# A change to a kernel

A Trainium2 kernel in Tile. Each change is traced through the code before it is run; then its result is given, and at the end why.

## The inputs

From the reference program:

~~~python
D_MODEL = 2048
BATCH = 1
SEQ = 512
DEPTH = 1
DEC_BATCH = 1
DEC_SEQ = 64
PAST_LEN = 512
CHUNK = 64
N_HEADS = 8
HEAD_DIM = 128
ATTN_W = N_HEADS * HEAD_DIM
CONV_GROUPS = 8
CONV_CH = D_MODEL - ATTN_W
CONV_WIDTH = 3
IN_COLS = 3 * ATTN_W + 3 * CONV_CH
D_FF = ((8 * D_MODEL + 3 * 256 - 1) // (3 * 256)) * 256
QBLOCK = 128
EPS = 1e-6
kernel_name = "stick_breaking_shortconv_hybrid_stream_step"
_drawn_inputs = setup_inputs
def setup_inputs(seed: int = 0) -> dict:
    key = jax.random.key(seed)
    ks = jax.random.split(key, 20)
    f32 = jnp.float32
    nrm = lambda k, shape, s: jax.random.normal(k, shape, f32) * s
    return {
        "x_prompt": nrm(ks[0], (BATCH, SEQ, D_MODEL), 1.0),
        "x_sample": nrm(ks[1], (DEC_BATCH, DEC_SEQ, D_MODEL), 1.0),
        "cache_k": nrm(ks[2], (DEPTH, DEC_BATCH, PAST_LEN, N_HEADS, HEAD_DIM), 1.0),
        "cache_v": nrm(ks[3], (DEPTH, DEC_BATCH, PAST_LEN, N_HEADS, HEAD_DIM), 1.0),
        "state_conv": nrm(ks[4], (DEPTH, DEC_BATCH, CONV_WIDTH - 1, CONV_CH), 1.0),
        "g_norm1": 1.0 + nrm(ks[5], (DEPTH, D_MODEL), 0.01),
        "w_in": nrm(ks[6], (DEPTH, D_MODEL, IN_COLS), D_MODEL ** -0.5),
        "g_q": 1.0 + nrm(ks[7], (DEPTH, HEAD_DIM), 0.01),
        "g_k": 1.0 + nrm(ks[8], (DEPTH, HEAD_DIM), 0.01),
        "conv_w": nrm(ks[9], (DEPTH, CONV_WIDTH, CONV_CH), CONV_WIDTH ** -0.5),
        "g_attn_out": 1.0 + nrm(ks[10], (DEPTH, ATTN_W), 0.01),
        "g_conv_out": 1.0 + nrm(ks[11], (DEPTH, CONV_CH), 0.01),
        "w_out": nrm(ks[12], (DEPTH, D_MODEL, D_MODEL), D_MODEL ** -0.5),
        "g_norm2": 1.0 + nrm(ks[13], (DEPTH, D_MODEL), 0.01),
        "w_gate": nrm(ks[14], (DEPTH, D_MODEL, D_FF), D_MODEL ** -0.5),
        "w_up": nrm(ks[15], (DEPTH, D_MODEL, D_FF), D_MODEL ** -0.5),
        "w_down": nrm(ks[16], (DEPTH, D_FF, D_MODEL), D_FF ** -0.5),
    }
def setup_inputs(seed=0):
    import zlib
    import numpy as np
    out = dict(_drawn_inputs(seed))
    spreads = {}
    factors = {'g_norm1': 3.739,
     'g_q': 8.0,
     'g_k': 5.404,
     'g_attn_out': 47.129,
     'g_conv_out': 43.536,
     'g_norm2': 31.593,
     'state_conv': 3.977}
    for name, (base, spread) in spreads.items():
        noise = np.random.default_rng([zlib.crc32(name.encode()), seed]).standard_normal(out[name].shape)
        drawn = base * np.exp(spread * noise) if base else spread * noise
        out[name] = __import__('jax').numpy.asarray(drawn.astype(out[name].dtype))
    for name, factor in factors.items():
        out[name] = (out[name] * factor).astype(out[name].dtype)
    return out
~~~

## The kernel

This version passes the check below. Parts that the changes do not touch are left out, as marked.

~~~python
import heapq
import math
from contextlib import ExitStack
import concourse.bass as bass
import concourse.tile as tile
from concourse import mybir
from concourse.masks import make_identity
from concourse._compat import with_exitstack
F32 = mybir.dt.float32
F32R = mybir.dt.float32r
AF = mybir.ActivationFunctionType
ALU = mybir.AluOpType
PSUM = bass.MemoryType.PSUM
P = 128
TP = 512
TS = 64
T = TP + TS
HALF = T // 2
HALVES = ((0, HALF), (HALF, T))
BK = 32
D = 2048
KD = D // P
NH = 8
AW = NH * P
NG = 8
CW = NG * P
FF = 5632
NFF = FF // P
CH = 4
EPS = 1e-6
NEG = -1.0e30
QB = TP // P
NP = KD // 2
NFP = NFF // 2
DC = D // 256
SLOTS = 7
FORMS = 7
DOWN = (
# ... lines 39 to 44 left out
HEADS_A = (
# ... lines 46 to 49 left out
NA = len(HEADS_A)
def down_calls():
    done, calls, gone = [0] * DC, [], 0
    for d, a, b in DOWN:
        assert done[d] == a and b <= gone + SLOTS
        done[d] = b
        calls.append([p + SLOTS for p in range(gone, min(done)) if p + SLOTS < NFP])
        gone = min(done)
    assert gone == NFP
    return calls
class Pipeline:
    def __init__(self):
        self.now, self.seq, self.heap = 0, 0, []
    def spawn(self, gen, delay=0):
        self.seq += 1
        heapq.heappush(self.heap, (self.now + delay, self.seq, gen))
    def run_due(self):
        while self.heap and self.heap[0][0] <= self.now:
            gen = heapq.heappop(self.heap)[2]
            try:
                self.spawn(gen, next(gen))
            except StopIteration:
                pass
    def tick(self):
        self.now += 1
        self.run_due()
    def flush(self):
        while self.heap:
            self.now = max(self.now, self.heap[0][0])
            self.run_due()
# ... lines 80 to 86 left out
):
# ... lines 88 to 92 left out
    yp, ys = y_prompt[0], y_sample[0]
# ... lines 94 to 96 left out
    const = ctx.enter_context(tc.tile_pool(name="const", bufs=1, side="left"))
    wpool = ctx.enter_context(tc.tile_pool(name="wpool", bufs=2, side="left"))
    rpool = ctx.enter_context(tc.tile_pool(name="rpool", bufs=1, side="left"))
    tmp = tc.alloc_tile_pool(name="tmpa", bufs=2, side="left")
    rpad = ctx.enter_context(tc.tile_pool(name="rpad", bufs=1, side="right"))
    rpad.tile([P, 56], F32, name="rpad_t")
    ypool = tc.alloc_tile_pool(name="ypool", bufs=1, reuse_waits="tile", side="right")
    tpool = tc.alloc_tile_pool(name="tpool", bufs=1, reuse_waits="tile", side="right")
    xpool = tc.alloc_tile_pool(name="xpool", bufs=1, side="right")
    lpool = tc.alloc_tile_pool(name="lpool", bufs=1, reuse_waits="tile", side="left")
# ... lines 107 to 112 left out
    ps_pj = ctx.enter_context(tc.tile_pool(name="ps_pj", bufs=3, space=PSUM))
    ps_z = tc.alloc_tile_pool(name="ps_z", bufs=1, space=PSUM)
    def misc(name):
        return ps_z.tile([P, 512], F32, tag="misc", name=name, bufs=2)
# ... lines 117 to 121 left out
    UNITS = {n - NA: (kind, i, 0, NP) for n, (kind, i) in enumerate(HEADS_A)}
    gu = [(kind, fp, 0, NP) for fp in range(NFP) for kind in ("gate", "up")]
    NGU = len(gu)
    calls = down_calls()
    gu += [("down", d, a, b - a) for d, a, b in DOWN]
    NU = len(gu)
# ... lines 128 to 130 left out
    raw_tile = {"A": wpool.tile([P, 2, 2048], F32, tag="raw", name="raw_a", bufs=1)}
    def weight_raw(i):
        src, nk, ncol = specs[i]
        raw = raw_tile["A"][:, i % 2, : nk * ncol]
        return raw, raw.rearrange("p (k c) -> p k c", k=nk), src
    def weight_split(i):
        nk, ncol = specs[i][1:]
        hi = wpool.tile([P, 2048], F32R, tag="whi", name=f"whi{i}")[:, : nk * ncol]
        lo = wpool.tile([P, 2048], F32R, tag="wlo", name=f"wlo{i}")[:, : nk * ncol]
        ready.append((hi.rearrange("p (k c) -> p k c", k=nk), lo.rearrange("p (k c) -> p k c", k=nk)))
        return hi, lo
    def weight_parts(raw, hi, lo, a, b, lo_eng):
        nc.scalar.copy(out=hi[:, a:b], in_=raw[:, a:b])
        lo_eng.tensor_tensor(out=lo[:, a:b], in0=raw[:, a:b], in1=hi[:, a:b].bitcast(F32), op=ALU.subtract)
    raws = {}
    def load_weight():
        i = len(raws)
        raws[i], raw3, src = weight_raw(i)
        nc.sync.dma_start(out=raw3, in_=src)
    def split_weight(lo_eng):
        raw = raws[len(ready)]
        n = specs[len(ready)][1] * specs[len(ready)][2]
        hi, lo = weight_split(len(ready))
        for a in range(0, n, 1024):
            weight_parts(raw, hi, lo, a, a + 1024, lo_eng)
# ... lines 156 to 160 left out
        def pieces_of(j):
            hi, lo = weight_split(j)
            for a in range(0, 2048, 512):
                weight_parts(raws[j][:, :2048], hi, lo, a, a + 512, nc.vector)
                yield 7
# ... lines 166 to 178 left out
    def product(ps, whi, wlo, csl, frame, nk, a, b):
        for k in range(nk):
            xhi, xlo = frame(k)
            for n, (w_, x_) in enumerate(((whi, xhi), (wlo, xhi), (whi, xlo))):
                mm(ps, w_[:, k, csl], x_[:, a:b], start=(k == 0 and n == 0), stop=(k == nk - 1 and n == 2))
            pipe.tick()
    def split(hi, lo, src, lo_eng=None):
        cast = nc.scalar.copy(out=hi, in_=src)
        (lo_eng or nc.vector).tensor_tensor(out=lo, in0=src, in1=hi.bitcast(F32), op=ALU.subtract)
        return cast.ins
    def parts(name, bufs=2):
        t = tmp.tile([P, 2, HALF], F32R, tag="hl", name=name, bufs=bufs)
        return t[:, 0], t[:, 1]
    ident = const.tile([P, P], F32, name="ident")
    make_identity(nc, ident)
    oner = const.tile([P, P], F32R, name="oner")
    nc.vector.tensor_scalar(out=oner, in0=ident, scalar1=0.0, scalar2=1.0, op0=ALU.mult, op1=ALU.add)
    rows = {}
    def load_vectors():
        r0 = 0
        for name, ap, n in (("gq", g_q[0], 1), ("gk", g_k[0], 1),
                            ("ga", g_attn_out[0], NH), ("gc", g_conv_out[0], NG),
                            ("cw", conv_w[0].rearrange("w d -> (w d)"), 3 * NG),
                            ("st", state_conv[0, 0].rearrange("w d -> (w d)"), 2 * NG), ("g2", g_norm2[0], KD)):
            rows[name] = r0
            nc.sync.dma_start(out=vraw[r0 : r0 + n, :], in_=ap.rearrange("(r c) -> r c", c=P))
            r0 += n
    g1c = const.tile([P, KD], F32, name="g1c")
    vec = const.tile([P, P], F32, name="vec")
    gqs = const.tile([P, 1], F32, name="gqs")
    def turn_vectors(ps):
        nc.tensor.transpose(ps[:, :P], vraw, ident)
        nc.vector.tensor_copy(vec, ps[:, :P])
        nc.vector.tensor_scalar(out=gqs, in0=vec[:, rows["gq"] : rows["gq"] + 1], scalar1=1.0 / math.sqrt(P),
                                scalar2=None, op0=ALU.mult)
    epsc = const.tile([P, 1], F32, name="epsc")
    nc.vector.memset(epsc, EPS)
    def col(name, i=0):
        return vec[:, rows[name] + i : rows[name] + i + 1]
    def rsqrt_mean(dst, src, n, width):
        ms = tmp.tile([P, HALF], F32, tag="ms", name="ms", bufs=1)[:, :width]
        y = tmp.tile([P, HALF], F32, tag="acc", name="y", bufs=1)[:, :width]
        t = tmp.tile([P, HALF], F32, tag="t", name="t", bufs=1)[:, :width]
        nc.vector.tensor_scalar(out=ms, in0=src, scalar1=1.0 / n, scalar2=EPS, op0=ALU.mult, op1=ALU.add)
        nc.scalar.activation(out=y, in_=ms, func=AF.Ln)
        nc.scalar.activation(out=y, in_=y, func=AF.Exp, scale=-0.5)
        nc.vector.tensor_tensor(out=t, in0=y, in1=y, op=ALU.mult)
        nc.vector.scalar_tensor_tensor(out=t, in0=t, scalar=-0.5, in1=ms, op0=ALU.mult, op1=ALU.mult)
        nc.vector.scalar_tensor_tensor(out=dst, in0=t, scalar=1.5, in1=y, op0=ALU.add, op1=ALU.mult)
    def channel_sums(src_hi, src_lo, a, b, name):
        ps = misc(name)[:, : b - a]
        mm(ps, oner, src_hi, start=True, stop=False)
        mm(ps, oner, src_lo, start=False, stop=True)
        return ps
# ... lines 233 to 235 left out
    def room(n, c):
        if c is not None:
            return [h for h in free if h == ("AB"[c], n % 2)]
        if UNITS[n][3] <= 4:
            lone = [h for h in free if (h[0], 1 - h[1]) not in free]
            return (lone or free)[-1:]
        both = [[(t, 0), (t, 1)] for t in "AB" if (t, 0) in free and (t, 1) in free]
        return both[0] if both else []
    hold = []
    def source(n, c):
        kind, i, a, m = UNITS[n]
        if n >= 0:
            w = {"gate": w_gate, "up": w_up, "down": w_down}[kind]
            c0 = 2 * i * P + (c or 0) * P
        else:
            w, c0 = w_in, {"qk": c * AW + i * P, "v": 2 * AW + (2 * i + c) * P, "gb": 3 * AW + (2 * i + c) * P,
                           "gh": 3 * AW + (1 + c) * CW + i * P}[kind]
        wide_ = P if c is not None else 2 * P
        return w[2 * a * P : 2 * (a + m) * P, c0 : c0 + wide_].rearrange("(k p) c -> p k c", p=P), wide_, m
# ... lines 255 to 276 left out
    def weight_sums(n):
        st, m, tt = unit[n], UNITS[n][3], nc.vector.tensor_tensor
        st["a21"], st["a22"] = (region[n, 1][0][:, :, q, :] for q in range(2))
        st["s1"] = spool[0].tile([P, NP, P], F32, tag="s1", name="s1")[:, :m]
# ... lines 281 to 291 left out
    def prepare(n, p_):
# ... lines 293 to 302 left out
        src = {1: "a11", 2: "a12", 3: "a12", 4: "a22", 5: "s1", 6: "a11", 7: "a21"}[p_]
        slot_turn[0] += 1
        whl = wpool.tile([P, 2, NP, P], F32R, tag=("whi", "wlo")[slot_turn[0] % 2], name="whl")[:, :, :m]
# ... lines 306 to 325 left out
    def one_sum(n):
        st = unit[n]
        if "sums" not in st:
            st["sums"] = weight_sums(n)
        st["summed"] = next(st["sums"]) or 0
    def multiply(ps, n, p_, start):
        whl, xs_ = operand.pop((n, p_)), frames(n, p_)
        for j, (xh, xl) in enumerate(xs_):
            for q, (w_, x_) in enumerate(((0, xh), (1, xh), (0, xl))):
                mm(ps, whl[:, w_, j, :], x_, start=(start and j == 0 and q == 0),
                   stop=(j == len(xs_) - 1 and q == 2), skip_group_check=True)
            pipe.tick()
    def frames(n, p_):
        kind, _, a, m = UNITS[n]
        if n < 0:
            return [a_frame(p_, j) for j in range(NP)]
        if kind == "down":
            return [(slots[a + j][p_ - 1][:, 0, :], slots[a + j][p_ - 1][:, 1, :]) for j in range(m)]
        if p_ < 3:
            return h2a[p_ - 1 :: 2]
        if p_ == 3:
            return b22s
        return [(frame_sum(p_, j, 0), frame_sum(p_, j, 1)) for j in range(m)]
    def run(n, p_, early=False):
        st = unit[n]
        kind, fp = UNITS[n][:2]
        def kept(tag):
            t = tmp.tile([P, HALF], F32, tag=tag, name="part", bufs=1)
            nc.scalar.copy(out=t, in_=st["y"])
            return t
        def done(c, i, ps, part=None):
            if n < 0:
                a_finish(n, c, i, ps, part)
            elif kind != "down":
                finish(kind, fp, c, i, ps, part)
            elif n in last:
                store_y(n, c, i)
# ... lines 363 to 378 left out
        if p_ == 1:
            st["y"] = ps_pj.tile([P, HALF], F32, tag="pj", name="psy")
            multiply(st["y"], n, 1, True)
            st["p1"] = kept("ms")
        elif p_ == 2:
            x = ps_z.tile([P, 512], F32, tag="z0", name="psx2")[:, :HALF]
            multiply(x, n, 2, True)
            if n == 0:
                def later_done():
                    yield 6
                    done(0, 0, x, st["p1"])
# ... lines 390 to 398 left out
        elif p_ == 7:
            st["w"] = ps_z.tile([P, 512], F32, tag=f"z{n % 2 + 1}", name="psw")[:, :HALF]
# ... lines 401 to 413 left out
        elif p_ == 3 and early:
            st["v"] = ps_pj.tile([P, HALF], F32, tag="pj", name="psv")
# ... lines 416 to 426 left out
    b11 = xpool.tile([P, NP, 2, HALF], F32R, name="b11")
    bod = xpool.tile([P, NP, 2, 2, HALF], F32R, name="bod")
    b12a = lpool.tile([P, NP - 1, 2, HALF], F32R, tag="rb", name="b12a")
    b12b = lpool.tile([P, 2, HALF], F32R, tag="s1", name="b12b")
    vecs = lpool.tile([P, T + 4], F32, tag="u", name="vecs")
# ... lines 432 to 435 left out
    UW = T + 4
    def a_frame(p_, j):
        if p_ == 1:
            t = b11[:, j]
        elif p_ in (2, 3):
            t = bod[:, j, p_ - 2]
        elif p_ in (5, 6):
            t = t12a[j][:, p_ - 5]
        else:
            t = t34a[j][:, {7: 0, 4: 1}[p_]]
        return t[:, 0, :], t[:, 1, :]
    R1 = None
    XCH = ((0, 1), (1, 2)) + tuple((k, k + 2) for k in range(2, KD, 2))
    xin, xsn = {}, {}
    def load_x(c):
        k0, k1 = XCH[c]
        j, o = k0 // 2, k0 % 2 * 4 * P
        if o == 0:
            xin[f"t{j}"] = tpool.tile([P, 8 * P], F32, tag=f"t{j}", name=f"xin{j}")
        xin[c] = xin[f"t{j}"][:, o : o + 4 * (k1 - k0) * P].rearrange("p (i c) -> p i c", i=4)
        nc.sync.dma_start(out=xin[c], in_=xp[:, k0 * P : k1 * P].rearrange("(i p) c -> p i c", p=P))
    def load_s(c, queue=nc.sync):
        t = tmp.tile([P, 2, HALF], F32, tag="hl", name="xsn", bufs=3).rearrange("p i t -> p (i t)")
        xsn[c] = t[:TS, : 4 * P]
        queue.dma_start(out=xsn[c], in_=xs[:, 4 * c * P : 4 * (c + 1) * P])
    stp = {}
    banks = {}
    def turn_x(kt, low=None):
# ... lines 464 to 466 left out
        psx = ps_z.tile([P, 512], F32, tag=f"z{kt % 2}", name=f"psx{kt}")
# ... lines 468 to 480 left out
        if q == 0:
            stp[j] = ypool.tile([P, 2, T], F32, tag=f"y{j}", name=f"st{j}")
# ... lines 483 to 498 left out
    def x_sums(j, tag):
# ... lines 500 to 502 left out
        b11s = tmp.tile([P, HALF], F32, tag="ms", name="b11s", bufs=1)
        b22s = tmp.tile([P, HALF], F32, tag="t", name="b22s", bufs=1)
        nc.scalar.activation(out=b11s, in_=ev[:, :HALF], func=AF.Copy, scale=ge)
        nc.scalar.activation(out=b22s, in_=od[:, HALF:], func=AF.Copy, scale=go)
        ta, tb = (tmp.tile([P, 2, HALF], F32, tag=tag, name="tab", bufs=3 if tag == "hl" else 2) for _ in range(2))
# ... lines 508 to 514 left out
    def x_parts(j):
        ta, tb = tabs.pop(j)
        two = t12a[j] = tpool.tile([P, 2, 2, HALF], F32R, tag=f"t{j}", name=f"t12a_{j}")
        split(two[:, :, 0, :], two[:, :, 1, :], ta)
        t34a[j] = ypool.tile([P, 2, 2, HALF], F32R, tag=f"y{j}", name=f"t34a_{j}")
        split(t34a[j][:, :, 0, :], t34a[j][:, :, 1, :], tb)
    def square(src, acc, eng):
        if eng is nc.vector:
            eng.scalar_tensor_tensor(out=src, in0=src, scalar=1.0, in1=src, op0=ALU.mult, op1=ALU.mult, accum_out=acc)
        else:
            eng.activation(out=src, in_=src, func=AF.Square, accum_out=acc)
    def x_squares(j):
        for c in ((0, 1) if j == 0 else (j + 1,)):
            for i in range(4):
                square(xin[c][:, i, :], ssx[:, i, c : c + 1], nc.vector if i == 3 else nc.scalar)
    def store_x(j):
        nc.sync.dma_start(out=xt_dram[2 * j : 2 * j + 2].rearrange("k p t -> p k t"), in_=stp[j])
    def e_tile(name):
        return tmp.tile([P, 2, HALF], F32, tag="e", name=name).rearrange("p i t -> p (i t)")
    def hl_tile(name):
        return tmp.tile([P, 2, HALF], F32, tag="hl", name=name, bufs=3).rearrange("p i t -> p (i t)")
    LAG = 3
    with tc.manual_schedule(engines={mybir.EngineType.Activation, mybir.EngineType.DVE, mybir.EngineType.SP}):
        wv = {}
        def raw0(q):
            return raw_tile["A"][:, q // 2, q % 2 * 1024 : (q % 2 + 1) * 1024]
        def load_wv(v, q, a=0, b=4):
            c0 = 2 * AW + 2 * v * P
            nc.sync.dma_start(out=raw0(q).rearrange("p (k c) -> p k c", k=4)[:, a:b],
                              in_=w_in[(4 * q + a) * P : (4 * q + b) * P, c0 : c0 + 2 * P]
                              .rearrange("(k p) c -> p k c", p=P))
        def split_wv(v, q, a=0, b=4):
            if q % 2 == 0 and a == 0:
                wv[v, q // 2] = [wpool.tile([P, 2048], F32R, tag=tag, name=tag) for tag in ("whi", "wlo")]
            a, b = 256 * a, 256 * b
            hi, lo = (t[:, q % 2 * 1024 : (q % 2 + 1) * 1024][:, a:b] for t in wv[v, q // 2])
            if v == q == a == 0:
                nc.vector.tensor_copy(hi, raw0(q)[:, a:b])
                return lambda: nc.vector.tensor_tensor(out=lo, in0=raw0(q)[:, a:b], in1=hi.bitcast(F32), op=ALU.subtract)
            split(hi, lo, raw0(q)[:, a:b])
# ... lines 555 to 578 left out
        v0ps = [[ps_pj.tile([P, HALF], F32, tag="pj", name="pj") if (c, i) != (1, 1) else
                 ps_z.tile([P, 512], F32, tag="z2", name="pjz")[:, :HALF] for i in range(2)] for c in range(2)]
        def step0(v, banks_, kt):
            for c in range(2):
                for i in range(2):
                    if kt % 2:
                        t = bod[:, kt // 2, i]
                    else:
                        t = b11[:, kt // 2] if i == 0 else b12a[:, kt // 2] if kt < KD - 2 else b12b
                    for n, (w_, x_) in enumerate(((0, 0), (1, 0), (0, 1))):
                        w3 = wv[v, kt // 8][w_].rearrange("p (k c) -> p k c", k=8)
                        mm(banks_[c][i], w3[:, kt % 8, c * P : (c + 1) * P], t[:, x_, :], start=(kt == 0 and n == 0),
                           stop=(kt == KD - 1 and n == 2))
# ... lines 592 to 630 left out
        v1ps = [[(ps_z.tile([P, 512], F32, tag=f"z{c + 1}", name="pjz") if c == i else misc("pjm"))[:, :HALF]
                 for i in range(2)] for c in range(2)]
        load_columns([("A", 0)])
        R1 = rpool.tile([P, T], F32, tag="R", name="R1", bufs=2)
        def row_pieces():
            return [(i * P, P if i < 4 else TS) for i in range(5)]
# ... lines 637 to 660 left out
    e1 = [lpool.tile([P, UW - 2], F32, tag=f"c{c}", name="E1")[:, :T] for c in range(2)]
# ... lines 662 to 664 left out
    def first_scale():
        yield 5
        psr, psv = (ps_z.tile([P, 512], F32, tag=tag, name=name) for tag, name in (("z1", "ps_r1"), ("z2", "ps_vec")))
# ... lines 668 to 678 left out
    def plain_tokens(E, h, lag):
        yield lag
        pa = misc("tok_p")
        for i in range(4):
            nc.tensor.transpose(pa[:, i * P : (i + 1) * P], E[:, i * P : (i + 1) * P], ident)
        t = hl_tile("tokp")[:, :TP].rearrange("p (i d) -> p i d", d=P)
        for i in range(4):
# ... lines 686 to 689 left out
        pb = misc("tok_q")
        nc.tensor.transpose(pb[:TS, :P], E[:, TP:T], ident)
        tz = hl_tile("toks")[:TS, :P]
        nc.scalar.activation(out=tz, in_=pb[:TS, :P], func=AF.Copy, scale=rst[:TS, 4:5])
        nc.sync.dma_start(out=vs[:, h, :], in_=tz)
        nc.sync.dma_start(out=v_dram[h][TP:], in_=tz)
    def tokens(E, dst, dst_s, dram, lag):
        yield lag
        t = hl_tile("tok")
        nc.vector.transpose(out=t, in_=E)
        for g in range(0, P, BK):
            rows = t[g : g + BK].rearrange("j (t c) -> j t c", c=BK)
            for b, to in ((TP, dst), (T, dram)):
                if to is not None:
                    nc.sync.dma_start(out=to[:, g : g + BK].rearrange("(t j) c -> j t c", j=BK),
                                      in_=rows[:, : b // BK])
        for a in range(TP, T, BK):
            nc.sync.dma_start(out=dst_s[a - TP : a - TP + BK].rearrange("j (g c) -> g j c", c=BK), in_=t[:, a : a + BK])
    def last_tokens(E, dst, dst_s, dram, lag):
        yield lag
        pa = misc("tok_a")
        for i in range(4):
            nc.tensor.transpose(pa[:, i * P : (i + 1) * P], E[:, i * P : (i + 1) * P], ident)
        ta = hl_tile("tok")[:, :TP]
        nc.scalar.copy(out=ta, in_=pa)
# ... lines 715 to 719 left out
        pb = misc("tok_b")
        nc.tensor.transpose(pb[:, :P], E[:, T - P : T], ident)
        tb = hl_tile("tokz")[:, :P]
        nc.scalar.copy(out=tb, in_=pb[:, :P])
# ... lines 724 to 728 left out
    cstate = rpool.tile([P, 2, 2, NG], F32, name="cstate")
    def pieces(a, b):
        return ((a, min(b, TP), 0),) + (((TP, b, 2),) if b > TP else ())
    def normed(n, h, c, a, b, s2, E):
        yield 12 if n == -2 else 24 if n == 4 - NA else 20
# ... lines 734 to 749 left out
    def group_scale(acc_, bufs):
        for a, b in HALVES:
            ss = misc("ssg")[:, :HALF]
            mm(ss, oner.bitcast(F32), acc_[:, a:b], start=True, stop=True)
            yt = tmp.tile([P, 2, HALF], F32, tag="hl", name="ytg", bufs=bufs)
# ... lines 755 to 762 left out
    def a_finish(n, c, i, ps, part):
        if UNITS[n][0] == "gb" and c == i == 0:
            def later():
                yield 12
                a_done(n, c, i, ps, part)
            pipe.spawn(later())
        else:
            a_done(n, c, i, ps, part)
    def a_done(n, c, i, ps, part):
        kind, g = UNITS[n][:2]
        a, b = HALVES[i]
        if kind in ("v", "qk"):
            if (n, c) not in etile:
                etile[n, c] = (lpool.tile([P, UW - 2], F32, tag=f"c{n + 2}", name="E2")[:, :T]
                               if n > -3 and c == 0 else e_tile(f"E{n}"))
            E = etile[n, c]
# ... lines 779 to 783 left out
            if kind == "qk":
                sq = hl_tile("sq")[:, :HALF] if c == i == 1 else bank
                s2 = tmp.tile([P, 2, HALF], F32R, tag="hl", name="s2", bufs=3)
# ... lines 787 to 796 left out
        if kind == "gh":
            if g not in ctile:
                ctile[g] = lpool.tile([P, UW - 2], F32, tag=f"c{g % 2}", name="c")
            cg = ctile[g]
            seen[n, i] = seen.get((n, i), 0) + 1
            if seen[n, i] == 1:
                nc.vector.tensor_tensor(out=cg[:, a:b], in0=ps, in1=part, op=ALU.add)
                nc.vector.tensor_tensor(out=cg[:, a:b], in0=cg[:, a:b], in1=R1[:, a:b], op=ALU.mult)
                nc.gpsimd.tensor_tensor(out=cg[:, a:b], in0=cg[:, a:b], in1=R1[:, a:b], op=ALU.mult)
                return
            if g not in utile:
                utile[g] = lpool.tile([P, UW], F32, tag="u", name="u")
                nc.gpsimd.memset(utile[g][:, 0:2], 0.0)
                for r in range(2):
                    nc.gpsimd.tensor_copy(utile[g][:, TP + 2 + r : TP + 3 + r], col("st", r * NG + g))
            u = utile[g]
            if part is not None:
# ... lines 814 to 821 left out
            if seen[n] == 2:
                nc.gpsimd.tensor_copy(cstate[:, 0, :, g], u[:, TP : TP + 2])
                nc.gpsimd.tensor_copy(cstate[:, 1, :, g], u[:, UW - 2 : UW])
                nc.scalar.activation(out=cg, in_=u[:, 0 : UW - 2], func=AF.Copy, scale=col("cw", g))
                for r in (1, 2):
                    nc.vector.scalar_tensor_tensor(out=cg, in0=u[:, r : UW - 2 + r], scalar=col("cw", r * NG + g),
                                                   in1=cg, op0=ALU.mult, op1=ALU.add)
                for p0, p1, o in pieces(0, T):
                    nc.gpsimd.tensor_tensor(out=cg[:, p0 + o : p1 + o], in0=cg[:, p0 + o : p1 + o], in1=R1[:, p0:p1],
                                            op=ALU.mult)
            return
# ... lines 833 to 835 left out
        m = tmp.tile([P, 2, HALF], F32R, tag="hl", name="mc", bufs=3)
        src = ps
# ... lines 838 to 843 left out
        if not accc:
            accc.append(rpool.tile([P, T], F32, tag="R", name="accc", bufs=2))
# ... lines 846 to 848 left out
        else:
            nc.scalar.activation(out=sq, in_=o_, func=AF.Square)
            nc.gpsimd.tensor_tensor(out=accc[0][:, a:b], in0=accc[0][:, a:b], in1=sq, op=ALU.add)
        nc.scalar.activation(out=m[:, 0], in_=o_, func=AF.Copy, scale=col("gc", g))
        nc.vector.scalar_tensor_tensor(out=m[:, 1], in0=o_, scalar=col("gc", g), in1=m[:, 0].bitcast(F32),
# ... lines 854 to 858 left out
    raw_tile["B"] = lpool.tile([P, 2, 2048], F32, tag="rb", name="raw_b")
# ... lines 860 to 869 left out
    def mixed_conv(k):
        return mixc[:, k, 0, :], mixc[:, k, 1, :]
    for k_ in range(2, 4):
        prepare(*order[k_])
    for k_, (n, p_) in enumerate(order):
# ... lines 875 to 881 left out
        if (n, p_) == (-1, 3):
            xpool.release()
            cpool = tc.alloc_tile_pool(name="cpool", bufs=1, reuse_waits="tile", side="right")
            mixc = cpool.tile([P, NG, 2, T], F32R, name="mixc")
# ... lines 886 to 889 left out
        if (n, p_) == (-1, 7):
            first = next_weight(), ps_pj.tile([P, HALF], F32, tag="pj", name="pjo")
# ... lines 892 to 894 left out
    bpool = tc.alloc_tile_pool(name="bpool", bufs=1, reuse_waits="tile", side="left")
    qf, kf = (bpool.tile([P, T], F32, name=name) for name in ("qf", "kf"))
    qh, ql, kh, kl = (bpool.tile([P, TP], F32R, name=name) for name in ("qh", "ql", "kh", "kl"))
    cK = bpool.tile([P, 4, P], F32, name="cK")
    ws = bpool.tile([P, 320], F32, name="ws")
    kcT = bpool.tile([P, TP], F32, name="kcT")
    neg1r, trir = (bpool.tile([P, P], F32R, name=name) for name in ("neg1r", "trir"))
    m01, mneg = (bpool.tile([P, P], F32, name=name) for name in ("m01", "mneg"))
    s01, sneg = (bpool.tile([P, TS], F32, name=name) for name in ("s01", "sneg"))
    cV = bpool.tile([P, 4, P], F32, name="cV")
    vtok = bpool.tile([P, 5, P], F32, name="vtok")
    sph, spl = (bpool.tile([P, T], F32R, name=name) for name in ("sph", "spl"))
    pr0, pr2 = (bpool.tile([P, n], F32, name=name) for name, n in (("pr0", TP), ("pr2", 384)))
    ph0, pl0 = (bpool.tile([P, TP], F32R, name=name) for name in ("ph0", "pl0"))
    ph1, pl1, s0h, s0l = (bpool.tile([P, 384], F32R, name=name) for name in ("ph1", "pl1", "s0h", "s0l"))
    vz = bpool.tile([P, 2, P], F32R, name="vz")
    def load_qk(h):
        nc.sync.dma_start(out=qf, in_=qk_dram[h, 0])
        nc.sync.dma_start(out=kf, in_=qk_dram[h, 1])
    def split_qk():
        split(qh, ql, qf[:, :TP])
        split(kh, kl, kf[:, :TP])
    def load_cached_keys(h):
        nc.sync.dma_start(out=cK, in_=ck[:, h, :].rearrange("(i p) d -> p i d", p=P))
    def fetch_v(h):
        first = nc.sync.dma_start(out=vtok[:, 4], in_=v_dram[h][T - P :])
        with tc.issue_after(first.ins):
            nc.sync.dma_start(out=vtok[:, :4], in_=v_dram[h][:TP].rearrange("(i p) d -> p i d", p=P))
        nc.sync.dma_start(out=cV, in_=cv[:, h, :].rearrange("(i p) d -> p i d", p=P))
# ... lines 924 to 926 left out
    fetch_v(0)
    nc.vector.tensor_scalar(out=neg1r, in0=ident, scalar1=0.0, scalar2=-1.0, op0=ALU.mult, op1=ALU.add)
    onef = oner.bitcast(F32)
    neg1f = neg1r.bitcast(F32)
    nc.gpsimd.affine_select(out=m01, in_=neg1f, compare_op=ALU.is_ge, fill=0.0, base=0,
                            pattern=[[-1, P]], channel_multiplier=1)
    nc.vector.tensor_copy(trir, m01)
    trif = trir.bitcast(F32)
    nc.gpsimd.affine_select(out=m01, in_=onef, compare_op=ALU.is_ge, fill=0.0, base=-1,
                            pattern=[[1, P]], channel_multiplier=-1)
    nc.vector.tensor_scalar(out=mneg, in0=m01, scalar1=-NEG, scalar2=NEG, op0=ALU.mult, op1=ALU.add)
    nc.gpsimd.affine_select(out=s01, in_=onef[:, :TS], compare_op=ALU.is_ge, fill=0.0, base=TS - 1,
                            pattern=[[1, TS]], channel_multiplier=-1)
    nc.gpsimd.memset(s01[:TS, :], 0.0)
    nc.vector.tensor_scalar(out=sneg, in0=s01, scalar1=-NEG, scalar2=NEG, op0=ALU.mult, op1=ALU.add)
    x2t = []
    PLAIN = 4
    def load_x2():
        j = len(x2t)
        if j < NP:
            x2t.append(ypool.tile([P, 2, T], F32, tag=f"y{j}", name=f"x2_{j}"))
            if j >= PLAIN:
                nc.sync.dma_start(out=x2t[j], in_=xt_dram[2 * j : 2 * j + 2].rearrange("k p t -> p k t"))
# ... lines 950 to 952 left out
    for h in range(NH):
        t = tpool.tile([P, 2, T], F32R, tag=f"t{h}", name=f"mixa{h}")
        mixa.append((t[:, 0, :], t[:, 1, :]))
    def x2(kt):
        return x2t[kt // 2][:, kt % 2, :]
    def out_proj(frame, R, after=None, before=None, first=None):
        for c in range(D // 256):
# ... lines 960 to 963 left out
            for j in range(2):
                kt = 2 * c + j
                for a, b in HALVES:
                    if first and kt == a == 0:
                        ps = first[1]
                    else:
                        ps = ps_pj.tile([P, HALF], F32, tag="pj", name="pjo")
# ... lines 971 to 974 left out
                    def finish_out(wait, ps=ps, kt=kt, a=a, b=b):
                        yield wait
                        nc.vector.tensor_tensor(out=ps, in0=ps, in1=R[:, a:b], op=ALU.mult)
                        nc.vector.tensor_tensor(out=x2(kt)[:, a:b], in0=ps, in1=x2(kt)[:, a:b], op=ALU.add)
                    pipe.spawn(finish_out(3 if after and kt == a == 0 else 0))
                    pipe.run_due()
                if first and j and c < PLAIN:
                    nc.gpsimd.dma_start(out=x2t[c], in_=xt_dram[2 * c : 2 * c + 2].rearrange("k p t -> p k t"),
                                        accum_op=ALU.add)
                if after:
                    after(kt)
    def state_out():
        yield 9
        pst = misc("ps_state")
        nc.tensor.transpose(pst[:32, :P], cstate.rearrange("p a r g -> p (a r g)"), ident)
        cst = rpool.tile([32, P], F32, name="cst")
        nc.scalar.copy(out=cst, in_=pst[:32, :P])
        nc.sync.dma_start(out=conv_prompt[0, 0].rearrange("r (g c) -> (r g) c", c=P), in_=cst[:16, :])
        nc.sync.dma_start(out=conv_sample[0, 0].rearrange("r (g c) -> (r g) c", c=P), in_=cst[16:, :])
    def softplus(dst, ps, scratch):
        nc.scalar.activation(out=scratch, in_=ps, func=AF.Abs)
        nc.scalar.activation(out=scratch, in_=scratch, func=AF.Exp, scale=-1.0)
        nc.scalar.activation(out=scratch, in_=scratch, func=AF.Ln, bias=1.0)
        nc.vector.scalar_tensor_tensor(out=dst, in0=ps, scalar=0.0, in1=scratch, op0=ALU.max, op1=ALU.add)
    kw = dict(start=False, skip_group_check=True)
    bt = {}
    def open_b():
        bt["accA"] = rpool.tile([P, T], F32, tag="R", name="accA", bufs=2)
        hl = [tmp.tile([P, 2, HALF], dt, tag="hl", name="hbl", bufs=3).rearrange("p i t -> p (i t)") for dt in (F32, F32, F32R)]
        e_, v_ = (tmp.tile([P, 2, HALF], F32R, tag="e", name="hbe").rearrange("p i t -> p (i t)")[:, :512] for _ in range(2))
        bt["pr"], bt["sp"] = [pr0, hl[0][:, :384], pr2], hl[1]
        bt["s1h"], bt["s1l"] = (hl[2][:, q * 256 : (q + 1) * 256] for q in range(2))
        bt["ph"], bt["pl"] = [ph0, ph1, e_[:, :256]], [pl0, pl1, e_[:, 256:]]
        v_ = v_.rearrange("p (f i d) -> p f i d", f=2, d=P)
        bt["vh"], bt["vl"] = ([v_[:, f, 0], v_[:, f, 1], vz[:, f]] for f in range(2))
        bt["v2"] = v_
    def split_v():
        split(bt["v2"][:, 0], bt["v2"][:, 1], vtok[:, 0:2, :])
        split(bt["vh"][2], bt["vl"][2], vtok[:, 2, :])
    def keys_cached(h):
        kc = ps_pj.tile([P, 512], F32, tag="pj", name="kc")
        for i in range(4):
            nc.tensor.transpose(kc[:, i * P : (i + 1) * P], cK[:, i, :], ident)
        nc.scalar.copy(out=kcT, in_=kc)
        if h + 1 < NH:
            load_cached_keys(h + 1)
    width = (512, 384, 256)
    full = (512, 384, 384)
    def attend(h):
# ... lines 1024 to 1026 left out
        def scores(i):
            kk, q0 = slice(i * P, (i + 1) * P), i * P
            if i == 3:
                mm(zb[i], kf[:, kk], qf[:, q0:TP], stop=False, **kw)
                return
            for n, (a_, b_) in enumerate(((kh, qh), (kl, qh), (kh, ql))):
                mm(zb[i], a_[:, kk], b_[:, q0:TP], start=(n == 0), stop=False, skip_group_check=True)
        for b in (2, 1, 0):
            z[b] = ps_z.tile([P, 512], F32, tag=f"z{b}", name=f"z{b}")
# ... lines 1036 to 1043 left out
            for i in blocks:
                nc.gpsimd.tensor_tensor(out=pb[i][:, :P], in0=pb[i][:, :P], in1=m01, op=ALU.mult)
            split(ph[b], pl[b], pr[b][:, : width[b]])
            if b == 2:
                nc.gpsimd.tensor_tensor(out=pb[2][:, P:], in0=pb[2][:, P:], in1=pb[3], op=ALU.add)
                split(s1h, s1l, pb[2])
            if b == 1:
                nc.gpsimd.tensor_tensor(out=pb[1][:, P:], in0=pb[1][:, P:], in1=pb[2], op=ALU.add)
                split(s0h, s0l, pb[1])
            yield 3 if b else 1
# ... lines 1054 to 1061 left out
        softplus(sp[:, :320], zs[:, :320], sp[:, :320])
        nc.gpsimd.tensor_tensor(out=sp[:, 256:320], in0=sp[:, 256:320], in1=s01, op=ALU.mult)
        sums = sp[:, 320:]
        nc.gpsimd.tensor_copy(sums[:, 192:256], sp[:, 256:320])
        for b in (2, 1, 0):
            nc.gpsimd.tensor_tensor(out=sums[:, b * TS : (b + 1) * TS], in0=sums[:, (b + 1) * TS : (b + 2) * TS],
                                    in1=sp[:, (b + 1) * TS : (b + 2) * TS], op=ALU.add)
        yield 8
        if h == 0:
            split_v()
        def sample_weights():
            mm(zs[:, :320], trir, sph[:, :320], stop=False, **kw)
            mm(zs[:, :320], trir, spl[:, :320], stop=False, **kw)
            mm(zs[:, :256], neg1r, sph[:, 320:], stop=False, **kw)
            mm(zs[:, :256], neg1r, spl[:, 320:], stop=True, **kw)
            nc.vector.scalar_tensor_tensor(out=zs[:, 256:320], in0=zs[:, 256:320], scalar=0.0, in1=sneg,
                                           op0=ALU.min, op1=ALU.add)
            nc.scalar.activation(out=ws, in_=zs[:, :320], func=AF.Exp)
        def weights(b):
            for i in ((2, 3) if b == 2 else (b,)):
                nc.vector.scalar_tensor_tensor(out=zb[i][:, :P], in0=zb[i][:, :P], scalar=0.0, in1=mneg,
                                               op0=ALU.min, op1=ALU.add)
            nc.scalar.activation(out=pr[b][:, : full[b]], in_=z[b][:, : full[b]], func=AF.Exp)
            return split(ph[b], pl[b], pr[b][:, : width[b]])
# ... lines 1086 to 1113 left out
        sq = [tmp.tile([P, HALF], F32, tag=tag, name="sqa", bufs=1) for tag in ("ms", "t")]
        def squares(q):
            a, b = HALVES[q]
            if h == 0:
                nc.gpsimd.tensor_copy(accA[:, a:b], sq[q])
            else:
                eng = nc.vector if h == NH - 1 else nc.gpsimd
                eng.tensor_tensor(out=accA[:, a:b], in0=accA[:, a:b], in1=sq[q], op=ALU.add)
        def mixed(ps, a, b):
            nc.scalar.activation(out=hi[:, a:b], in_=ps, func=AF.Copy, scale=ga)
            nc.vector.scalar_tensor_tensor(out=lo[:, a:b], in0=ps, scalar=ga, in1=hi[:, a:b].bitcast(F32),
                                           op0=ALU.mult, op1=ALU.subtract)
        yield 2
        vh, vl = bt["vh"], bt["vl"]
        po = ps_pj.tile([P, 512], F32, tag="pj", name="po")
        mm(po[:, 384:512], vtok[:, 3, :], pb[3], start=True, stop=False, skip_group_check=True)
        for i in (2, 1, 0):
            for n, (a_, b_) in enumerate(((vh, ph), (vl, ph), (vh, pl))):
                mm(po[:, i * P : 512], a_[i], b_[i][:, : 512 - i * P], stop=(i == 0 and n == 2), **kw)
            if i == 2:
                yield 3
                sample_weights()
            elif i == 1:
                yield 3
        mixed(po, 0, TP)
        nc.scalar.activation(out=sq[0], in_=po[:, :HALF], func=AF.Square)
        squares(0)
        nc.scalar.activation(out=sq[1][:, : TP - HALF], in_=po[:, HALF:], func=AF.Square)
        yield 1
        os_ = zs[:, 384 : 384 + TS]
# ... lines 1144 to 1152 left out
    PERIOD = 29
    def heads():
        yield 9
        open_b()
        yield 3
        for h in range(NH):
            pipe.spawn(attend(h))
            yield PERIOD
# ... lines 1161 to 1168 left out
    tmp = tc.alloc_tile_pool(name="tmp", bufs=2, reuse_waits="tile", side="left")
    lpad = tc.alloc_tile_pool(name="lpad", bufs=1, side="left")
    lpad.tile([P, 64], F32, name="lpad_t")
    pipe.spawn(group_scale(accA, 2), 9)
    h2pool = tc.alloc_tile_pool(name="h2pool", bufs=1, reuse_waits="tile", side="left")
    SB = 2 * FORMS
    h2s = [h2pool.tile([P, n * SB, HALF], F32R, tag=f"s{n}", name=f"h2_s{n}") for n in (2, 1)]
    h2z = h2pool.tile([P, 3 * KD - 3 * SB, HALF], F32R, tag="z", name="h2_z")
# ... lines 1177 to 1180 left out
    w2pool = tc.alloc_tile_pool(name="w2pool", bufs=1, reuse_waits="tile", side="left")
    spool[0] = w2pool
    raw_tile["B"] = w2pool.tile([P, 2, 2048], F32, name="raw_b")
    w2pool.tile([P, NP, P], F32, tag="s1", name="s1_0")
    apool = tc.alloc_tile_pool(name="apool", bufs=1, reuse_waits="tile", side="left")
    acc2 = [apool.tile([P, HALF], F32, name=f"acc2_{i}") for i in range(2)]
    wanted += [(0, 1), (1, 1), (0, 0), (1, 0)] + [(n, c) for n in range(2, NGU) for c in range(2)]
    wanted += [(n, None) for n in range(NGU, NU)]
    down = {}
    t12_dram = tc.dram_tile([2, NP - 1, P, 2, HALF], F32, name="t12_dram")
    t34 = []
    def frame_sums(j):
        ev, od = x2(2 * j), x2(2 * j + 1)
        ge, go = col("g2", 2 * j), col("g2", 2 * j + 1)
        b11 = tmp.tile([P, HALF], F32, tag="ms", name="b11", bufs=1)
        b22 = tmp.tile([P, HALF], F32, tag="t", name="b22", bufs=1)
        nc.scalar.activation(out=b11, in_=ev[:, :HALF], func=AF.Copy, scale=ge)
        nc.scalar.activation(out=b22, in_=od[:, HALF:], func=AF.Copy, scale=go)
        t1, t2 = (tmp.tile([P, HALF], F32, tag="y", name="ta") for _ in range(2))
        t3, t4 = (tmp.tile([P, HALF], F32, tag="r", name="tb") for _ in range(2))
        nc.vector.scalar_tensor_tensor(out=t1, in0=ev[:, HALF:], scalar=ge, in1=b11, op0=ALU.mult, op1=ALU.subtract)
        z = j == NP - 1
        (nc.vector if z else nc.gpsimd).tensor_tensor(out=t2, in0=b22, in1=t1, op=ALU.subtract)
        nc.vector.scalar_tensor_tensor(out=t3, in0=ev[:, HALF:], scalar=ge, in1=b22, op0=ALU.mult, op1=ALU.subtract)
        yield 4
        nc.vector.scalar_tensor_tensor(out=t4, in0=od[:, :HALF], scalar=go, in1=t2, op0=ALU.mult, op1=ALU.subtract)
        for q, t in enumerate((t1, t2)):
            form = down["t12z"][:, q] if z else tmp.tile([P, 2, HALF], F32R, tag="hl", name="t12f")
# ... lines 1209 to 1212 left out
        t34.append(ypool.tile([P, 2, 2, HALF], F32R, tag=f"y{j}", name=f"t34_{j}"))
        for q, t in enumerate((t3, t4)):
            split(t34[j][:, q, 0], t34[j][:, q, 1], t)
    def after_b2(kt):
        for i, (a, b) in enumerate(HALVES):
# ... lines 1218 to 1225 left out
            else:
                sq = tmp.tile([P, HALF], F32, tag="sq", name="sq2")
                nc.scalar.activation(out=sq, in_=src, func=AF.Square)
                nc.gpsimd.tensor_tensor(out=acc2[i], in0=acc2[i], in1=sq, op=ALU.add)
        if kt % 2:
            nc.sync.dma_start(out=x2_dram[kt - 1 : kt + 1].rearrange("k p t -> p k t"), in_=x2t[kt // 2])
# ... lines 1232 to 1237 left out
    def before_b2(c):
        if c == 3:
            load_columns([("B", 0), ("B", 1)])
        elif c == D // 256 - 2:
            load_columns([("A", 0)])
        elif c == D // 256 - 1:
            load_columns([("A", 1)])
    out_proj(lambda k: mixa[k], accA, after_b2, before_b2)
    R2 = rpool.tile([P, T], F32, tag="R", name="R2", bufs=2)
    def row_scale2():
        yield 19
        for i, (a, b) in enumerate(HALVES):
            ss = misc("ss2")[:, :HALF]
            mm(ss, oner.bitcast(F32), acc2[i], start=True, stop=True)
            y, t = (tmp.tile([P, HALF], F32, tag=tag, name="y2") for tag in ("y", "r"))
# ... lines 1253 to 1261 left out
    tpool = tc.alloc_tile_pool(name="tpool", bufs=1, reuse_waits="tile", side="right")
    t12 = tpool.tile([P, 2, NP - 1, 2, HALF], F32R, name="t12")
    t12z = down["t12z"] = tpool.tile([P, 2, 2, HALF], F32R, tag="t12z", name="t12z")
    def load_t12():
        yield 3
        for q in (1, 0):
            nc.sync.dma_start(out=t12[:, q].bitcast(F32), in_=t12_dram[q].rearrange("j p f t -> p j f t"))
            yield 6
    pipe.spawn(load_t12())
    def frame_sum(p_, j, f):
        q = {5: 0, 6: 1, 7: 0, 4: 1}[p_]
        return t34[j][:, q, f, :] if p_ in (7, 4) else t12[:, q, j, f, :] if j < NP - 1 else t12z[:, q, f, :]
    gates = {}
    hid = {}
    def put_form(fp, n, src):
        t = tmp.tile([P, 2, HALF], F32R, tag="hl", name="form")
        split(t[:, 0], t[:, 1], src)
        q = nc.gpsimd if fp == NFP - 1 else nc.sync
        q.dma_start(out=hid_dram[fp][2 * n - 2 : 2 * n].rearrange("f p t -> p f t"), in_=t.bitcast(F32))
    def put_forms(fp, c, i):
        h = hid[fp]
        def both(a, b, out, op=ALU.subtract):
            (nc.vector if fp else nc.gpsimd).tensor_tensor(out=out, in0=a, in1=b, op=op)
        if (c, i) != (0, 1):
            put_form(fp, {(0, 0): 1, (1, 0): 2, (1, 1): 3}[c, i], h[c, i])
# ... lines 1287 to 1315 left out
    def finish(kind, fp, c, i, ps, part=None):
        a, b = HALVES[i]
        if kind == "gate":
            s = gates[c, i] = tmp.tile([P, HALF], F32, tag="r" if i else "y", name="gs")
        else:
            s = tmp.tile([P, HALF], F32, tag="sq", name="ut") if c == i else h2pool.tile([P, HALF], F32, tag="hx", name="ux", bufs=2)
# ... lines 1322 to 1340 left out
    early = {0, 1}
    for n in range(2, NU):
        if n == NGU - 2:
            order += [(n + 1, 1), (n + 1, 2), (n, 3), (n + 1, 6), (n + 1, 7), (n + 1, 5), (n, 4)]
            continue
        if n == NGU - 1:
            order += [(n, 3), (n, 4), (n + 1, 1), (n + 1, 2), (n + 1, 6), (n + 1, 7), (n + 1, 5)]
            continue
        if n + 1 < NU:
            order.append((n + 1, 1))
        order += [(n, 3), (n, 4)] if n + 1 < NU else [(n, 4), (n, 3)]
        if n + 1 < NU:
            order += [(n + 1, p_) for p_ in (2, 6, 7, 5)]
    visits = {d: [n for n in range(NGU, NU) if UNITS[n][1] == d] for d in range(DC)}
    first, last = {v[0] for v in visits.values()}, {v[-1] for v in visits.values()}
    residual = {}
# ... lines 1357 to 1360 left out
    def take_blocks(d):
# ... lines 1362 to 1367 left out
        elif d < 3:
            t = down["t"] if d == 1 else ypool.tile([P, 4, HALF], F32, tag=f"y{NP - 1}", name=f"acc{d}")
            four = [t[:, q, :] for q in range(4)]
        elif d < 6:
            four = [pool.tile([P, HALF], F32, tag=tag, name=f"acc{d}", bufs=2)
                    for pool, tag in (((tmp, "y"), (tmp, "r")) if d == 4 else ((tmp, "sq"), (h2pool, "hx")))
                    for _ in range(2)]
        else:
            pool, tag = (tmp, "hl") if d == 6 else (rpool, "R")
            two = [pool.tile([P, 2, HALF], F32, tag=tag, name=f"acc{d}", bufs=2) for _ in range(2)]
            four = [t[:, q, :] for t in two for q in range(2)]
        for q, ap in enumerate(four):
            acc[d, q // 2, q % 2] = ap
    def open_blocks():
        for name, pool, n, tag in (("z", h2pool, 6, "z"), ("t", tpool, 4, "t12z"), ("ax", down["pool"], 2, "ax")):
            down[name] = pool.tile([P, n, HALF], F32, tag=tag, name=f"acc_{name}")
    def add_residual(d):
        for c in range(2):
            for i, (a, b) in enumerate(HALVES):
                nc.gpsimd.dma_start(out=acc[d, c, i], in_=x2_dram[2 * d + c][:, a:b], accum_op=ALU.add)
    def load_pair(p):
        q = p % SLOTS
# ... lines 1390 to 1402 left out
    def store_blocks(n, c, i):
        d = UNITS[n][1]
        src, c0, f0 = acc[d, c, i], (2 * d + c) * P, HALVES[i][0]
        n_p = min(HALF, TP - f0)
        def work():
            yield 9
            if not spare:
                spare.extend(down["pool"].tile([P, HALF], F32, tag=f"ob{k}", name="ob") for k in range(2))
            ob = spare.pop(0)
            nc.vector.transpose(out=ob, in_=src)
            spare.append(src)
            yield 5
            for k in range(P // BK):
                rows = ob[k * BK : (k + 1) * BK, :n_p].rearrange("j (t c) -> j t c", c=BK)
                cg = slice(c0 + k * BK, c0 + (k + 1) * BK)
                nc.sync.dma_start(out=yp[f0 : f0 + n_p, cg].rearrange("(t j) c -> j t c", j=BK), in_=rows)
            for a in range(n_p, HALF, BK):
                nc.sync.dma_start(out=ys[a - n_p : a - n_p + BK, c0 : c0 + P].rearrange("j (g c) -> g j c", c=BK),
                                  in_=ob[:, a : a + BK])
        pipe.spawn(work())
    rests = []
    def store_y(n, c, i):
        if n < NU - 1:
            store_blocks(n, c, i)
            return
        d = UNITS[n][1]
        src, cs, f0 = acc[d, c, i], slice((2 * d + c) * P, (2 * d + c + 1) * P), HALVES[i][0]
        r = HALF - 2 * P
        def put(f, ap, queue=nc.sync):
            rows, n_p = ap.shape[0], max(min(TP - f, ap.shape[0]), 0)
            if n_p:
                queue.dma_start(out=yp[f : f + n_p, cs], in_=ap[:n_p])
            if n_p < rows:
                queue.dma_start(out=ys[f + n_p - TP : f + rows - TP, cs], in_=ap[n_p:])
        def work():
            yield 3 if i < c else 6
            po = misc("pot")[:, : 3 * P]
            for q in range(3):
                w = min(P, HALF - q * P)
                nc.tensor.transpose(po[:w, q * P : (q + 1) * P], src[:, q * P : q * P + w], ident)
            yield 1
            ob = src[:, : 2 * P].rearrange("p (i c) -> p i c", c=P)
            nc.scalar.copy(out=ob, in_=po[:, : 2 * P].rearrange("p (i c) -> p i c", c=P))
            if len(rests) % 2 == 0:
                rests.append(spare.pop(0))
            else:
                rests.append(rests[-1])
            obs = rests[-1][:r, : P] if len(rests) % 2 else rests[-1][:r, P : 2 * P]
            nc.scalar.copy(out=obs, in_=po[:r, 2 * P :])
            yield 1
            if i == 0:
                nc.sync.dma_start(out=yp[: 2 * P, cs].rearrange("(i p) c -> p i c", p=P), in_=ob)
            else:
                put(f0, ob[:, 0, :])
                put(f0 + P, ob[:, 1, :])
            put(f0 + 2 * P, obs, nc.gpsimd if n == NU - 1 else nc.sync)
        pipe.spawn(work())
    turned = {(NGU - 1, 2): (0, 1), (NGU - 1, 6): (2, "w"), (NGU - 1, 7): (3, "w"), (NGU - 1, 5): (4,), (NGU - 1, 3): (5,)}
    PACE = 24
# ... lines 1462 to 1464 left out
    AHEAD = 4
    for k_ in range(2, AHEAD):
        prepare(*order[k_])
    for k_, (n, p_) in enumerate(order):
        if (n, p_) == (NGU - 1, 1):
# ... lines 1470 to 1472 left out
            down["pool"] = tc.alloc_tile_pool(name="dpool", bufs=1, reuse_waits="tile", side="left")
# ... lines 1474 to 1508 left out
_INS = ["x_prompt", "x_sample", "cache_k", "cache_v", "state_conv", "g_norm1", "w_in", "g_q", "g_k", "conv_w",
        "g_attn_out", "g_conv_out", "w_out", "g_norm2", "w_gate", "w_up", "w_down"]
_OUTS = [((1, 512, 2048), "float32"), ((1, 64, 2048), "float32"),
         ((1, 1, 512, 8, 128), "float32"), ((1, 1, 512, 8, 128), "float32"), ((1, 1, 2, 1024), "float32"),
         ((1, 1, 64, 8, 128), "float32"), ((1, 1, 64, 8, 128), "float32"), ((1, 1, 2, 1024), "float32")]
def kernel(**inputs):
# ... lines 1515 to 1521 left out
    for name in _INS:
        a = _np.ascontiguousarray(inputs[name])
        arrays[f"in_{name}_dram"] = a
        args.append(nc.dram_tensor(f"in_{name}_dram", a.shape, _mybir.dt.from_np(a.dtype), kind="ExternalInput").ap())
    for i, (shape, dtype) in enumerate(_OUTS):
        dt = _mybir.dt.from_np(_np.dtype(dtype))
        args.append(nc.dram_tensor(f"out_{i}_dram", shape, dt, kind="ExternalOutput").ap())
# ... lines 1529 to 1533 left out
~~~

## The check

Each version is built for the chip and then run in the instruction-level simulator with its race detector on. The run must end, and the outputs must be finite and agree with the reference within bounds. A version can fail by a data race, a semaphore race, a deadlock, NaN or inf, wrong values, a read of memory that it has not written, or a refusal by the build. The simulator fills memory that was never written with NaN and refuses most reads of bytes that still belong to an earlier tile. Tile gives a tile its slot at its first write; tiles of one tag take their slots in the order in which the code first writes them, while other ready work may be reordered; a deadlock over slots is found when the kernel is built. The race detector takes semaphore waits and drains, with what follows from them, as order. Queue order serves between TensorE's matmuls and transposes, except in the row-tile case below; on another engine it does not order a compute instruction's write after an earlier compute instruction's read, whatever the distance. It also counts as data races, when nothing orders them, two engines on one PSUM bank and 32-partition quadrant, reads included; two matmuls from different row tiles of one tiling mode into one bank and quadrant; and two Pool instructions in which different Q7 cores both read or both write the same 16 partitions, the cores being counted from each operand's start partition. A wait on an engine's compute instruction covers its earlier compute instructions. Most reads of SBUF or PSUM bytes last written under another tensor's name are refused, padding included.

## Change 1, to the kernel above

~~~diff
--- before.py
+++ after.py
@@ -1427,19 +1427,14 @@
             return
         d = UNITS[n][1]
         src, cs, f0 = acc[d, c, i], slice((2 * d + c) * P, (2 * d + c + 1) * P), HALVES[i][0]
-        r = HALF - 2 * P
-        def put(f, ap, queue=nc.sync):
-            rows, n_p = ap.shape[0], max(min(TP - f, ap.shape[0]), 0)
-            if n_p:
-                queue.dma_start(out=yp[f : f + n_p, cs], in_=ap[:n_p])
-            if n_p < rows:
-                queue.dma_start(out=ys[f + n_p - TP : f + rows - TP, cs], in_=ap[n_p:])
+        cuts = (0, P, TP - f0 if i else 2 * P, HALF)
+        r = HALF - cuts[2]
         def work():
             yield 3 if i < c else 6
             po = misc("pot")[:, : 3 * P]
             for q in range(3):
-                w = min(P, HALF - q * P)
-                nc.tensor.transpose(po[:w, q * P : (q + 1) * P], src[:, q * P : q * P + w], ident)
+                w = P if q < 2 else r
+                nc.tensor.transpose(po[:w, q * P : (q + 1) * P], src[:, cuts[q] : cuts[q] + w], ident)
             yield 1
             ob = src[:, : 2 * P].rearrange("p (i c) -> p i c", c=P)
             nc.scalar.copy(out=ob, in_=po[:, : 2 * P].rearrange("p (i c) -> p i c", c=P))
@@ -1452,10 +1447,11 @@
             yield 1
             if i == 0:
                 nc.sync.dma_start(out=yp[: 2 * P, cs].rearrange("(i p) c -> p i c", p=P), in_=ob)
+                nc.gpsimd.dma_start(out=yp[2 * P : HALF, cs], in_=obs)
             else:
-                put(f0, ob[:, 0, :])
-                put(f0 + P, ob[:, 1, :])
-            put(f0 + 2 * P, obs, nc.gpsimd if n == NU - 1 else nc.sync)
+                nc.sync.dma_start(out=yp[f0 : f0 + P, cs], in_=ob[:, 0, :])
+                nc.sync.dma_start(out=yp[f0 + P : TP, cs], in_=ob[: TP - f0 - P, 1, :])
+                nc.gpsimd.dma_start(out=ys[:, cs], in_=obs)
         pipe.spawn(work())
     turned = {(NGU - 1, 2): (0, 1), (NGU - 1, 6): (2, "w"), (NGU - 1, 7): (3, "w"), (NGU - 1, 5): (4,), (NGU - 1, 3): (5,)}
     PACE = 24
~~~

### Trace

1. The diff, hunk by hunk.
 - Hunk 1 removes the local helper `put` and the constant `r = HALF - 2 * P`. It adds `cuts` and `r = HALF - cuts[2]`. The third transpose changes its width and its source columns. It touches `src` (a [128, 288] accumulator block), `po` (PSUM tag "misc") and, through `r`, the strip `obs` in a `rests` block.
 - Hunk 2 replaces the `put` calls by direct DMAs into `yp` and `ys`. For i = 0 there is one sync and one gpsimd DMA; for i = 1 there are two sync DMAs and one gpsimd DMA.
 - No pool, tag, tile shape or explicit semaphore changes.

2. Values. TP = 512, P = 128, HALF = 288, and HALVES = ((0, 288), (288, 576)). The entry `TP - f0 if i else 2 * P` parses as `(TP - f0) if i else (2 * P)`.
 - i = 0: f0 = 0, cuts = (0, 128, 256, 288), r = 32.
 - i = 1: f0 = 288, TP − f0 = 224, cuts = (0, 128, 224, 288), r = 64.
 The list index is at most 2 in `cuts[q]`, so no index runs out.

3. Transposes, `nc.tensor.transpose(po[:w, q * P : (q + 1) * P], src[:, cuts[q] : cuts[q] + w], ident)`.
 - i = 0: q = 0 reads columns 0:128, q = 1 reads 128:256 and q = 2 reads 256:288 with w = 32. That is the same as before.
 - i = 1: q = 0 reads 0:128, q = 1 reads 128:256 and q = 2 reads 224:288 with w = 64, writing `po[:64, 256:384]`.
 The last source column is 288, which equals the block width. The output starts at partition 0, has 128 fp32 columns and lies inside one 2 KiB bank (384 × 4 = 1536 bytes). The operand shapes are legal: a 128 × 64 input gives 64 output partitions.

4. Does the wider third transpose damage the first two results? It now covers quadrants 0 and 1 of the bank instead of quadrant 0. The Trainium skill's PSUM page says that a clearing write clears bits and not data, over the bank and the written quadrants. No later matmul accumulates into `po`, so cleared bits change nothing. Columns 0:256 keep their data.

5. Does the copy over `src` destroy input of the third transpose? `ob = src[:, : 2 * P]` is written by `nc.scalar.copy(out=ob, in_=po[:, : 2 * P]...)`. For i = 1 the third transpose now reads columns 224:256 inside that written range, which the old 256:288 did not. This is a new write after read between TensorE and ScalarE. All three transposes are coded ahead of the copy, and `src` is a tracked tile view, so the copy gets a dependency on every overlapping earlier reader, q = 2 included. The copy also reads the bank that q = 2 writes, and accesses of two engines to one bank are serialised under Tile's bank tracking. The copy therefore waits for the third transpose's completion by both routes. An operand of a completed transpose has been read.

6. The strip `obs`. `rests[-1][:r, : P]` or `rests[-1][:r, P : 2 * P]` becomes 64 partitions high for i = 1.
 - The blocks in `spare` are `ob0`/`ob1` tiles [P, HALF] or earlier `src` views of 288 columns, so 64 × 128 at column 0 or 128 fits.
 - `nc.scalar.copy(out=obs, in_=po[:r, 2 * P :])` reads 32 or 64 partitions, exactly what q = 2 wrote for the same i. `r` is local to each `store_y` call, so a later call cannot alter it. No unwritten partition is read: for i = 1, partitions 32:64 of `po` columns 256:384 are new reads, and the 64-wide transpose writes them.

7. Can two strips in one `rests` block collide? The appends go by parity: the first strip of a pair takes columns 0:128, the second 128:256. With heights 32 and 64 in any order they stay in disjoint columns. The append and the copy have no yield between them, so parity cannot shift inside a coroutine. The extra partitions 32:64 belong to a block earlier read by `nc.vector.transpose(out=ob, in_=src)` over all partitions. That is a recorded access under that tile, coded earlier, so the new rows are covered by the same tracking.

8. Output rows, i = 0. `yp[: 2 * P, cs]` takes `ob`, tokens 0:256. `yp[2 * P : HALF, cs]` takes `obs`: 32 rows against r = 32. Tokens 256:288 are `src` columns 256:288. The values match.

9. Output rows, i = 1.
 - `yp[f0 : f0 + P, cs]` is 288:416, 128 rows from `ob[:, 0, :]`.
 - `yp[f0 + P : TP, cs]` is 416:512, 96 rows, against `ob[: TP - f0 - P, 1, :]` = 96 partitions. These are `src` columns 128:224.
 - `ys[:, cs]` is 64 rows, since `y_sample` is (1, 64, 2048), from `obs` of 64 partitions. `src` columns 224:288 are global tokens 512:576, sample tokens 0:63.
 The old code wrote ys 0:32 from `ob` rows 96:128 and ys 32:64 from the 32-row strip; the same tokens now arrive in order. Rows 96:128 of `ob[:, 1, :]` are copied but no longer sent, which does no harm.

10. Do DRAM writes overlap? The i = 0 rows 0:256 and 256:288 and the i = 1 rows 288:416 and 416:512 are disjoint. `ys` is written once per (c, i = 1) with a different `cs` for each c. `store_blocks` writes channel groups of other d. No byte has two writers on different queues.

11. DMA legality. Both sides are F32, so no cast occurs. SBUF partitions come from dim 0 and start at 0, rows are 128 × 4 = 512 bytes contiguous, and descriptor counts are tiny. The old guard `n == NU - 1` was already true here because `n < NU - 1` returns earlier, so the strip stays on gpsimd. The gpsimd DMA reads `obs` after the ScalarE copy through the recorded read after write.

12. Is a removed name still used? `put` was local to `store_y`, and both branches replace its calls. `cuts` and `r` are defined before `work` is spawned. The unseen part of `take_blocks` supplies some accumulator blocks, whose printed siblings are all 288 wide.

13. Weighing. No step left a fault. The riskiest new access is the third transpose's read of columns 224:256, which ScalarE then overwrites through `ob`. It is closed by the copy's own read of `po[:, : 2 * P]` in the bank the transpose writes and by the recorded access to `src`. The forecast is that this version runs through with the same values.

Verdict before the run: it passes the check (chance of passing: 95 in 100).

### Result

The version passed the check. It also gave the right result on a Trainium2 chip.

## Why change 1 passed

A near version read memory that it had not written, or went out of bounds:

~~~text
RuntimeError: Attempt to read data for psum tensor pot_26053 (id: 510) accessed memory that's potentially conflicting with
  - ss2_10199 (line 116, id: 266)
~~~

From that version to this one:

~~~diff
--- before.py
+++ after.py
@@ -1434,6 +1434,6 @@
             po = misc("pot")[:, : 3 * P]
             for q in range(3):
-                w = cuts[q + 1] - cuts[q]
-                nc.tensor.transpose(po[:w, q * P : (q + 1) * P], src[:, cuts[q] : cuts[q + 1]], ident)
+                w = P if q < 2 else r
+                nc.tensor.transpose(po[:w, q * P : (q + 1) * P], src[:, cuts[q] : cuts[q] + w], ident)
             yield 1
             ob = src[:, : 2 * P].rearrange("p (i c) -> p i c", c=P)
~~~

The change could most easily have broken at the PSUM read `nc.scalar.copy(out=ob, in_=po[:, : 2 * P]...)`. It takes all 128 partitions of columns 0:256, although for i = 1 only 96 tokens remain for `yp` in the second block.

The near version used `w = cuts[q + 1] - cuts[q]`. With cuts = (0, 128, 224, 288), q = 1 gives w = 96, so `po[96:128, 128:256]` was never written as "pot". Those bytes last belonged to `ss2`, another tile of the "misc" tag. The message names tensor `pot_26053` and the conflict `ss2_10199`, but not the reading instruction; that it was this copy is likely.

`w = P if q < 2 else r` fills both blocks to 128 rows. Columns 224:256 of `src` are therefore transposed twice: their rows in the second block are copied but not sent, and the third block sends them to `ys`. The copy to `obs` reads only `po[:r, 2 * P :]`, exactly what q = 2 writes (32 or 64 rows).

The deciding rule is in the check and the message: most reads of bytes last written under another tensor's name are refused. The near version's five DMAs (two for i = 0, three for i = 1) are unchanged and would not send rows 96:128, so a chip would probably still be right there (not run).

The trace in hindsight. Steps 3, 6 and 9 carry the forecast. Step 3 gives q = 1 columns 128:256, which implies 128 written rows, and step 6 matches the strip copy to its writer. The same test was never stated for `po[:, : 2 * P]`: that q = 0 and q = 1 must each write all 128 partitions. Step 9 notes that rows 96:128 are "copied but no longer sent" without asking who writes them in `po`. Step 13 names the overwrite of columns 224:256 as riskiest; that order holds too, but the near version failed elsewhere. Step 12 leaned on the left-out part of `take_blocks` for the block widths; the pass settles that doubt in the simulator, and the chip result was right.

To carry over. When a transpose is narrowed to the rows that will be sent, compare the partitions it writes with those the following PSUM copy reads, block by block and for each value of the loop index, because a reused PSUM slot still holds another tile's bytes.
